# A change to a kernel

A Trainium2 kernel in Tile. Each change is traced through the code before it is run; then its result is given, and at the end why.

## The inputs

From the reference program:

~~~python
D_MODEL = 1024
BATCH = 1
SEQ = 2048
DEPTH = 1
DEC_BATCH = 8
DEC_SEQ = 4
PAST_LEN = 2048
PAGE_SIZE = 128
NSA_HEADS = 8
NSA_KV = 2
NSA_HD = 64
NSA_REP = NSA_HEADS // NSA_KV
CMP_LEN = 32
CMP_STRIDE = 16
CMP_HID = 64
SEL_BLOCK = 64
SEL_TOPN = 8
WINDOW = 512
Q_BLOCK = 128
HG_HEADS = 4
HG_DK = 128
HG_DV = 128
HG_CHUNK = 64
N_BUCKETS = 32
MAX_DIST = 128
EPS = 1e-6
NEG = -1e30
FORCED = 1e9
A_WIDTH = NSA_HEADS * NSA_HD
A_KV = NSA_KV * NSA_HD
B_WIDTH = HG_HEADS * HG_DV
B_KEY = HG_HEADS * HG_DK
SPLIT_SIZES = (A_WIDTH, 6 * A_KV, 3 * NSA_HEADS, A_WIDTH, B_KEY, B_KEY, B_WIDTH, B_WIDTH, D_MODEL, D_MODEL)
IN_COLS = sum(SPLIT_SIZES)
kernel_name = 'nsa_hgrn2_gated_hybrid_step'
_drawn_inputs = setup_inputs
def setup_inputs(seed: int = 0) -> dict:
    key = jax.random.key(seed)
    k = jax.random.split(key, 32)
    n_pages = PAST_LEN // PAGE_SIZE
    n_pool = (DEC_BATCH * n_pages * 5) // 4
    win_buf = min(WINDOW, PAST_LEN)
    def nrm(kk, shape, s):
        return jax.random.normal(kk, shape, jnp.float32) * s
    pshape = (DEPTH, n_pool, PAGE_SIZE, NSA_KV, NSA_HD)
    wshape = (DEPTH, DEC_BATCH, win_buf, NSA_KV, NSA_HD)
    page_table = jax.random.permutation(k[9], n_pool)[:DEC_BATCH * n_pages].reshape(DEC_BATCH, n_pages).astype(jnp.int32)
    return {
        'x_prompt': nrm(k[0], (BATCH, SEQ, D_MODEL), 1.0),
        'x_sample': nrm(k[1], (DEC_BATCH, DEC_SEQ, D_MODEL), 1.0),
        'cache_cmp_k': nrm(k[2], pshape, 1.0),
        'cache_cmp_v': nrm(k[3], pshape, 1.0),
        'cache_sel_k': nrm(k[4], pshape, 1.0),
        'cache_sel_v': nrm(k[5], pshape, 1.0),
        'state_win_k': nrm(k[6], wshape, 1.0),
        'state_win_v': nrm(k[7], wshape, 1.0),
        'state_hgrn': nrm(k[8], (DEPTH, DEC_BATCH, HG_HEADS, HG_DK, HG_DV), 1.0),
        'page_table': page_table,
        'norm_g': 1.0 + nrm(k[10], (DEPTH, D_MODEL), 0.02),
        'w_in': nrm(k[11], (DEPTH, D_MODEL, IN_COLS), D_MODEL ** -0.5),
        'cmp_pos_k': nrm(k[12], (DEPTH, CMP_LEN, NSA_HD), 0.5),
        'cmp_w1_k': nrm(k[13], (DEPTH, CMP_LEN * NSA_HD, CMP_HID), (CMP_LEN * NSA_HD) ** -0.5),
        'cmp_w2_k': nrm(k[14], (DEPTH, CMP_HID, NSA_HD), 1.5 * CMP_HID ** -0.5),
        'cmp_pos_v': nrm(k[15], (DEPTH, CMP_LEN, NSA_HD), 0.5),
        'cmp_w1_v': nrm(k[16], (DEPTH, CMP_LEN * NSA_HD, CMP_HID), (CMP_LEN * NSA_HD) ** -0.5),
        'cmp_w2_v': nrm(k[17], (DEPTH, CMP_HID, NSA_HD), 1.5 * CMP_HID ** -0.5),
        'rel_bias': nrm(k[18], (N_BUCKETS, NSA_HEADS), 0.5),
        'hg_lower': nrm(k[19], (DEPTH + 1, B_KEY), 1.0),
        'hg_norm_g': 1.0 + nrm(k[20], (DEPTH, B_WIDTH), 0.02),
        'w_branch_a': nrm(k[21], (DEPTH, A_WIDTH, D_MODEL), A_WIDTH ** -0.5),
        'w_branch_b': nrm(k[22], (DEPTH, B_WIDTH, D_MODEL), B_WIDTH ** -0.5),
        'w_out': nrm(k[23], (DEPTH, D_MODEL, D_MODEL), D_MODEL ** -0.5),
        'final_g': 1.0 + nrm(k[24], (D_MODEL,), 0.02),
    }
def setup_inputs(seed=0):
    import zlib
    import numpy as np
    out = dict(_drawn_inputs(seed))
    spreads = {}
    factors = {'cache_cmp_k': 3.232,
     'cache_sel_k': 4.684,
     'cache_sel_v': 3.96,
     'cmp_pos_k': 6.878,
     'rel_bias': 3.703,
     'hg_norm_g': 8.0,
     'final_g': 2.854}
    for name, (base, spread) in spreads.items():
        noise = np.random.default_rng([zlib.crc32(name.encode()), seed]).standard_normal(out[name].shape)
        drawn = base * np.exp(spread * noise) if base else spread * noise
        out[name] = __import__('jax').numpy.asarray(drawn.astype(out[name].dtype))
    for name, factor in factors.items():
        out[name] = (out[name] * factor).astype(out[name].dtype)
    return out
~~~

## The kernel

This version passes the check below. Parts that the changes do not touch are left out, as marked.

~~~python
import math
from contextlib import ExitStack
import numpy as np
import concourse.bass as bass
import concourse.tile as tile
from concourse import mybir
from concourse._compat import with_exitstack
F32 = mybir.dt.float32
F32R = mybir.dt.float32r
F16 = mybir.dt.float16
BF = mybir.dt.bfloat16
I32 = mybir.dt.int32
AF = mybir.ActivationFunctionType
OP = mybir.AluOpType
AX = mybir.AxisListType
PSUM = bass.MemoryType.PSUM
# ... lines 17 to 41 left out
def shape_constants():
# ... lines 43 to 56 left out
    for pos, win in ((pos_s[near], 0), (pos_w, 1), (pos_c, 0)):
        rel = 2048 + t - pos[None, :]
        bad = (rel < 0) | (bool(win) & (rel >= 512))
        ohs.append(((_bucket(rel)[:, None, :] == np.arange(32)[None, :, None]) & ~bad[:, None, :]).reshape(128, -1))
        msk.append(np.where(bad, NEG, 0.0))
# ... lines 62 to 83 left out
    ov = np.clip(np.minimum(cs[:, None] + 32, bs[None, :] + 64) - np.maximum(cs[:, None], bs[None, :]), 0, None) / 16
    cov = np.zeros((128, 33), np.float32)
    cov[:127] = ov
# ... lines 87 to 123 left out
def trunk_kernel(ctx: ExitStack, tc: tile.TileContext, A, O):
    nc = tc.nc
    pe, ve, ac, gp, sy = nc.tensor, nc.vector, nc.scalar, nc.gpsimd, nc.sync
    def f(ap):
        return ap.bitcast(F32)
    con = ctx.enter_context(tc.tile_pool(name="con", bufs=1))
# ... lines 130 to 135 left out
    gp.affine_select(ident, ident, pattern=[[-1, 128]], compare_op=OP.not_equal, fill=1.0, base=0, channel_multiplier=1)
    gates = con.tile([128, 17, 24], F32, name="gates")
    def dram(name, shape):
        return scr.tile(shape, F32, name=name)
    def dram16(name, shape):
        return scr.tile(shape, F16, name=name)
# ... lines 142 to 163 left out
    def pow2_scale(mx, pool, ps, tag):
# ... lines 165 to 167 left out
        ve.tensor_scalar(un, un, TINY, None, op0=OP.max)
        ui = un.bitcast(I32)
        ve.tensor_scalar(ui, ui, 0x7F800000, None, op0=OP.bitwise_and)
        ve.tensor_scalar(un, un, 2.0 ** -14, None, op0=OP.mult)
        sc = pool.tile([128, 1], F32, name=tag + "s", bufs=3)
        ve.reciprocal(sc, un)
# ... lines 174 to 178 left out
    def track(col, src, rows=128):
        t_ = con.tile([128, 1], F32, name="trk", bufs=4)
        ve.tensor_reduce(t_[:rows], src, axis=AX.X if len(src.shape) == 2 else AX.XY, op=OP.max, apply_absolute_value=True)
        ve.tensor_tensor(mxs[:rows, col:col + 1], mxs[:rows, col:col + 1], t_[:rows], op=OP.max)
    def pow2_of(c0, n, ps, name):
        if n == 1:
            pe.transpose(ps[:, 0:128], mxs[:, c0:c0 + 1].to_broadcast([128, 128]), ident)
            out = con.tile([128, 1], F32, name=name)
            ve.tensor_reduce(out, ps[:, 0:128], axis=AX.X, op=OP.max)
            ve.tensor_scalar(out, out, TINY, None, op0=OP.max)
            oi = out.bitcast(I32)
            ve.tensor_scalar(oi, oi, 0x7F800000, None, op0=OP.bitwise_and)
            return out
        pe.transpose(ps[:n, 0:128], mxs[:, c0:c0 + n], ident)
        m = con.tile([9, 1], F32, name=name + "m")[:n]
        ve.tensor_reduce(m, ps[:n, 0:128], axis=AX.X, op=OP.max)
        ve.tensor_scalar(m, m, TINY, None, op0=OP.max)
        mi = m.bitcast(I32)
        ve.tensor_scalar(mi, mi, 0x7F800000, None, op0=OP.bitwise_and)
        dg = con.tile([9, 9], F32, name=name + "d")[:n, :n]
        ve.tensor_scalar(dg, ident[:n, :n], m, None, op0=OP.mult)
        mm(ps[:, 128:128 + n], ones9[:n], dg, True, True)
        out = con.tile([128, n], F32, name=name)
        ve.tensor_copy(out, ps[:, 128:128 + n])
        return out
    def near_rsqrt(ss, pool):
        y = pool.tile([128, 8], F32, name="rsq")[:ss.shape[0], :ss.shape[1]]
        yi, si = y.bitcast(I32), ss.bitcast(I32)
        ve.tensor_scalar(yi, si, 1, None, op0=OP.arith_shift_right)
        ve.tensor_tensor(yi, magic[:ss.shape[0], :ss.shape[1]], yi, op=OP.subtract)
        z = pool.tile([128, 8], F32, name="rsz")[:ss.shape[0], :ss.shape[1]]
        for c in (1.0, 9.0 / 64):
            ve.scalar_tensor_tensor(z, y, c, y, op0=OP.mult, op1=OP.mult)
            ve.tensor_mul(z, z, ss)
            ve.scalar_tensor_tensor(z, z, -10.0 / 3, z, op0=OP.add, op1=OP.mult)
            ve.scalar_tensor_tensor(y, z, 5.0, y, op0=OP.add, op1=OP.mult)
        return y
# ... lines 216 to 218 left out
    sob = con.tile([128, 1], F32, name="sob")
# ... lines 220 to 225 left out
    def make_projections(s2, st, sb):
# ... lines 227 to 242 left out
        tps = sb.enter_context(tc.tile_pool(name="tps", bufs=1, space=PSUM))
# ... lines 244 to 262 left out
        def load_x():
            with tc.tile_pool(name="xa", bufs=2, side="right") as xa, \
                    tc.tile_pool(name="xps", bufs=2, space=PSUM, side="right") as xps:
# ... lines 266 to 268 left out
                def fetch_x():
# ... lines 270 to 273 left out
                    xts.append(xt)
# ... lines 275 to 287 left out
                ve.reciprocal(sx, unx)
                for i, (t0, r) in enumerate(rows_of):
# ... lines 290 to 300 left out
                    ve.reciprocal(y, y)
# ... lines 302 to 325 left out
        def feature(kind, c0, j0, ahead):
# ... lines 327 to 330 left out
            def run(job, t0, n):
# ... lines 332 to 341 left out
                if t0 == 0:
                    S["o"] = wr.tile([128, T], F32, name="row", bufs=ROWS)
                    if kind == "zb":
# ... lines 345 to 354 left out
                else:
                    ac.activation(o, ps, AF.Tanh, scale=neg)
                    if kind[0] == "z":
                        ve.tensor_scalar(o, o, 1.0, None, op0=OP.add)
                        ve.scalar_tensor_tensor(o, ps, S["ug"] if kind == "zb" else neg, o, op0=OP.mult, op1=OP.mult)
            def done(job):
# ... lines 361 to 371 left out
                else:
                    if kind[0] == "z":
                        track(4 if kind == "z" else 5, S["o"])
                    sy.dma_start({"qb": qb_d, "z": sz_d, "zb": zb_d, "ma": ma_d, "mb": mb_d}[kind][rows], S["o"])
            for job in jobs:
                for t0, n in CHUNKS:
                    yield from run(job, t0, n)
# ... lines 379 to 400 left out
        def token(c0, n, names, ahead):
# ... lines 402 to 404 left out
            for i, (t0, r) in enumerate(rows_of):
# ... lines 406 to 419 left out
                if names is None:
                    sy.dma_start(ib_d[t0:t0 + r, c0 - 2840:c0 - 2840 + 256], o)
                    if i in (2, 9):
                        splits.pop(0)()
                    yield 1350
                    continue
                if n > 256:
                    ac.activation(gates[:r, i, :], ps[:, 256:280], AF.Exp, scale=neg[:r])
# ... lines 428 to 448 left out
            if n > 256:
                for gt in (gates[:, :16], gates[:32, 16]):
                    ve.tensor_scalar(gt, gt, 1.0, None, op0=OP.add)
                    ve.reciprocal(gt, gt)
        def weight_max(k):
            col, w, r0 = [(col, w, r0) for col, w in ((6, "w_branch_a"), (7, "w_branch_b"), (8, "w_out")) for r0 in range(0, A[w].shape[1], 256)][k]
# ... lines 455 to 457 left out
        def scale_qk():
            pq = pow2_of(0, 2, tps.tile([128, 512], F32, name="tp"), "pq")
            ve.reciprocal(sk, pq[:, 1:2])
# ... lines 461 to 465 left out
            ve.reciprocal(sq, sk)
            ve.tensor_scalar(sq, sq, QS, None, op0=OP.mult)
            ve.reciprocal(sv, pow2_of(2, 1, tps.tile([128, 512], F32, name="tp"), "pv"))
# ... lines 469 to 498 left out
        COLS += [(kd, c0 + 256 * i, 2 * i) for kd, c0, n in (("q", 0, 2), ("f", 2328, 2), ("qb", 1816, 2), ("ib", 2840, 2), ("zb", 3352, 2),
                                                             ("z", 1304, 2), ("ma", 3864, 4), ("mb", 4888, 4)) for i in range(n)]
        def projections():
            for k, (kind, c0, j0) in enumerate(COLS):
# ... lines 503 to 507 left out
                if kind == "ib":
                    yield from token(c0, 256, None, ahead)
                elif kind in ("cmp", "sel", "win"):
                    yield from token(c0, 280 if kind == "win" else 256, (kind + "_k", kind + "_v"), ahead)
                else:
                    yield from feature(kind, c0, j0, ahead)
                if kind in ("f", "qb"):
                    for p in range(2):
                        weight_max(parts.pop(0))
# ... lines 517 to 519 left out
                if kind in ("zb", "z"):
# ... lines 521 to 524 left out
            for i in range(2):
                for c, (t0, n) in enumerate(CHUNKS):
                    yield from gate(*late[i][1:], t0, n)
                    if c == 0:
                        fetch(late[i + 1][1])
            for c in range(6):
                if c < 5:
                    yield from gate(*late[2][1:], *CHUNKS[c])
                if c == 0:
                    fetch(late[3][1])
                else:
                    yield from gate(*late[3][1:], *CHUNKS[c - 1])
                    if c != 4:
                        free.append(min(c - 1, 3))
                        yield 0
        parts, splits = list(range(8)), []
        fs_done = set()
        free = []
        state = {"credit": 0.0, "it": projections(), "spent": 0.0, "end": False, "free": free, "env": env, "fps": fps, "wf": wf, "quarter": quarter}
        def fill(ns, until=None):
            state["credit"] = state["credit"] + ns if until is None else 1e18
            while state["credit"] > 0 and (until is None or until not in fs_done):
                x = next(state["it"], None)
                if x is None:
                    state["end"] = True
                    return
                state["credit"] -= x
                state["spent"] += x
            if until is not None:
# ... lines 554 to 560 stand in the diff
            pa = st.enter_context(tc.tile_pool(name="hpa", bufs=2, space=PSUM, side="right"))
            po = st.enter_context(tc.tile_pool(name="hpo", bufs=1, space=PSUM, side="right"))
            lm = hp.tile([128, 256], F32, name="X0").rearrange("p (l t) -> p l t", l=8)
            sy.dma_start(lm, A["c_lmask"].rearrange("p (l t) -> p l t", l=8))
            lmi = hc.tile([128, 4, 32], I32, name="lmi")
            ve.tensor_copy(lmi, lm[:, 4:])
            lm4 = hc.tile([128, 4, 32], F32, name="lm4")
            ve.tensor_copy(lm4, lm[:, :4])
            ATs = []
            for i in range(4):
                ATs.append(hc.tile([128, 4, 32], F32, name=f"AT{i}"))
                ve.memset(ATs[i], 0.0)
            rst = hc.tile([128, 256], F32, name="rst")
            sy.dma_start(rst, A["c_rst"][:, :256])
            rst4 = hc.tile([128, 32], F32, name="rst4")
            sy.dma_start(rst4, A["c_rst"][:, 2048:])
            bd = hc.tile([32, 8], F32, name="bd")
            sy.dma_start(bd, A["c_bdiag"])
            NC = 256
            NJ = NC // 128
            zbp = pow2_of(5, 1, po.tile([128, 512], F32, name="ov"), "zbp")
            ve.reciprocal(sob, zbp)
            ve.tensor_scalar(sob, sob, 1024.0, None, op0=OP.mult)
            def rsqrt(ss):
                n = ss.shape[0]
                ve.tensor_scalar(ss, ss, 1.0 / 128, EPS, op0=OP.mult, op1=OP.add)
                y = hp.tile([128, 8], F32, name="rsy", bufs=3)[:n, :ss.shape[1]]
                ve.tensor_scalar(y, near_rsqrt(ss, hp), sob[:n], 9.0 / 64, op0=OP.mult, op1=OP.mult)
                return y
            def gate_scale(o_sb, y, nt):
                ve.tensor_tensor(o_sb, o_sb, y[:, :, None].to_broadcast([128, nt, 128]), op=OP.mult)
            def beside_units():
                return state["env"]["tp"]()
            def gate_out(o_sb, zt, nt, place):
                pt = beside_units()
                for j in range(nt):
                    pe.transpose(pt[:, j * 128:j * 128 + 128], o_sb[:, j], ident)
                n = nt * 128
                g = zt
                ve.tensor_mul(g[:, :n], pt[:, :n], zt[:, :n])
                gh = hp.tile([128, NC], F16, name="gh", bufs=1)
                gl = hp.tile([128, NC], F16, name="gl", bufs=1)
                ac.activation(gh[:, :n], g[:, :n], AF.Copy)
                ve.tensor_sub(gl[:, :n], g[:, :n], gh[:, :n])
                for d, x in ((obh_d, gh), (obl_d, gl)):
                    to, x = place(d, x)
                    sy.dma_start(to, x)
            WIDE = {}
            def common(h, t0, n, L):
                sfx = "" if n == NC else "_s"
                def new(name, bufs=2):
                    if n != NC and name in ("Bk", "Kd"):
                        return WIDE[name][:, :n]
                    return hp.tile([128, n], F32, name=name + sfx, bufs=bufs if n == NC or name == "E" else 1)
# ... lines 615 to 622 left out
                ve.tensor_tensor_scan(G, rst if n == NC else rst4, lf, 0.0, op0=OP.mult, op1=OP.add)
                G4 = G.rearrange("p (b i) -> p b i", i=4)
                E = new("E", bufs=2)
                ve.tensor_tensor(E.rearrange("p (b i) -> p b i", i=4), G4, G4[:, :, 1:2].to_broadcast([128, n // 4, 4]), op=OP.subtract)
                Bq = new("Bq")
                Bk = new("Bk")
                ac.activation(Bq, E, AF.Exp)
                ac.activation(Bk, E, AF.Exp, scale=-1.0)
                gp.tensor_mul(Bq, Bq, qt)
                gp.tensor_mul(Bk, Bk, kt)
                Xo = new("Xo", bufs=3)
                ac.activation(Xo, G, AF.Exp)
                gp.tensor_mul(Xo, Xo, qt)
                GL = G.rearrange("p (b i) -> p b i", i=L)
                Kd = new("Kd")
                if n == NC:
                    for b in range(n // L):
                        ac.activation(Kd[:, b * L:(b + 1) * L], GL[:, b], AF.Exp, scale=-1.0, bias=GL[:, b, L - 1:L])
                else:
                    E2 = new("E", bufs=2)
                    ve.tensor_tensor(E2.rearrange("p (b i) -> p b i", i=L), GL[:, :, L - 1:L].to_broadcast([128, n // L, L]), GL, op=OP.subtract)
                    ac.activation(Kd, E2, AF.Exp)
                gp.tensor_mul(Kd, Kd, kt)
                eG = hp.tile([128, 8], F32, name="eG" + sfx, bufs=3)[:, :n // L]
                ac.activation(eG, GL[:, :, L - 1], AF.Exp)
                return G, qt, kt, Bq, Bk, Xo, Kd, eG
            def load_z(h, t0, n):
                zt = hp.tile([128, NC], F32, name="zt", bufs=6)
                sy.dma_start(zt[:, :n], zb_d[h * 128:(h + 1) * 128, t0:t0 + n])
                return zt
            S = [None] * 4
            def factors(c, h):
                t0 = c * NC
                G, qt, kt, Bq, Bk, Xo, Kd, eG = common(h, t0, NC, 128)
                v = hp.tile([128, NJ, 128], F32, name="v", bufs=3)
                sy.dma_start(v, ib_d[t0:t0 + NC, h * 128:(h + 1) * 128].rearrange("(j p) e -> p j e", p=128))
                Xs = []
                for li, L in enumerate(LEVELS):
                    nb = NC // (2 * L)
                    Gv = G.rearrange("p (b i) -> p b i", i=2 * L)
                    ref = Gv[:, :, L - 1:L].to_broadcast([128, nb, 2 * L])
                    X = hp.tile([128, NC], F32, name=f"X{li}")
                    Xv = X.rearrange("p (b i) -> p b i", i=2 * L)
                    if nb == 2:
                        for b in range(2):
                            ac.activation(Xv[:, b], Gv[:, b], AF.Abs, scale=-1.0, bias=Gv[:, b, L - 1:L])
                    else:
                        ve.tensor_tensor(Xv, Gv, ref, op=OP.subtract)
                        ac.activation(X, X, AF.Abs)
                    ac.activation(X, X, AF.Exp, scale=-1.0)
                    gp.tensor_mul(Xv[:, :, :L], Xv[:, :, :L], kt.rearrange("p (b i) -> p b i", i=2 * L)[:, :, :L])
                    gp.tensor_mul(Xv[:, :, L:], Xv[:, :, L:], qt.rearrange("p (b i) -> p b i", i=2 * L)[:, :, L:])
                    Xs.append(X)
                return dict(Bq=Bq, Bk=Bk, Xo=Xo, Kd=Kd, eG=eG, v=v, Xs=Xs, c=c, h=h)
            def scores(u):
                pk = po.tile([128, 512], F32, name="pk").rearrange("p (a b) -> p a b", a=4)
                for j in range(NJ):
                    pe.transpose(pk[:, j], u["Kd"][:, j * 128:(j + 1) * 128], ident)
                u["kd"] = hp.tile([128, NJ, 128], F32, name="kd")
                ac.activation(u["kd"], pk[:, :NJ], AF.Copy)
                p4 = pa.tile([128, 4, 128], F32, name="p4")
                first = set()
                for j in range(NJ):
                    prod = []
                    for li, (l, r) in reversed(list(enumerate([(x, x) for x in u["Xs"][2:]] + [(u["Bk"], u["Bq"])]))):
                        for b in range(4):
                            bs = slice(j * 128 + 32 * b, j * 128 + 32 * b + 32)
                            prod.append((b, p4[32 * b:32 * b + 32, 2 * j + 1, 32 * li:32 * li + 32], l[:, bs], r[:, bs]))
                    prod = prod[4:8] + prod[:4] + prod[8:]
                    for li, L in enumerate(LEVELS[:2]):
                        X = u["Xs"][li][:, j * 128:(j + 1) * 128]
                        for s0 in range(0, 128, 2 * L):
                            for c0 in range(s0, s0 + L, 32):
                                prod.append((c0 // 32, p4[c0:c0 + 32, 2 * j, s0 + L:s0 + 2 * L], X[:, c0:c0 + 32], X[:, s0 + L:s0 + 2 * L]))
# ... lines 697 to 701 left out
                for j in range(NJ):
                    near = p4[:, 2 * j + 1].rearrange("p (l t) -> p l t", l=4)
                    AT = ATs.pop(0)
                    ATs.append(AT)
# ... lines 706 to 708 left out
                    own = hp.tile([128, 32], F32, name="own")
                    each = hp.tile([128, 4, 32], F32, name="each")
# ... lines 711 to 713 left out
                    AT = AT.rearrange("p b t -> p (b t)")
                    u["AT"].append(AT)
                    yield
            def values(u, ss):
                h, v = u["h"], u["v"]
                pu = po.tile([128, 512], F32, name="pu").rearrange("p (a b) -> p a b", a=4)
                for j in range(NJ):
                    mm(pu[:, j], u["kd"][:, j], v[:, j], j == 0, True)
                ov = po.tile([128, 512], F32, name="ov").rearrange("p (a b) -> p a b", a=4)
                for j in range(NJ):
                    tj = slice(j * 128, (j + 1) * 128)
                    mm(ov[:, j], u["AT"][j], v[:, j], j == 0, S[h] is None)
                    if S[h] is not None:
                        mm(ov[:, j], u["Xo"][:, tj], S[h], False, True)
                    Sn = hc.tile([128, 128], F32, name=f"S{h}", bufs=2)
                    if S[h] is None:
                        ve.tensor_copy(Sn, pu[:, j])
                    else:
                        ve.scalar_tensor_tensor(Sn, S[h], u["eG"][:, j:j + 1], pu[:, j], op0=OP.mult, op1=OP.add)
                    S[h] = Sn
                    if j == 0:
                        yield
                o_sb = hp.tile([128, NJ, 128], F32, name="o_sb", bufs=5)
                ac.activation(o_sb, ov[:, :NJ], AF.Copy)
                for j in range(NJ):
                    jk = hp.tile([128, 128], BF, name="jk", bufs=1)
                    ac.activation(jk, ov[:, j], AF.Square, accum_out=ss[:, h * NJ + j:h * NJ + j + 1])
                if u["c"] == NP // NC - 1:
                    sy.dma_start(O["p_hgrn"][0, 0, h], S[h])
                return o_sb
            def sample_heads():
                def zeros(name, shape):
                    t_ = hc.tile([128] + shape, F32, name=name)
                    gp.memset(t_, 0.0)
                    return t_
                for nm in ("Bk", "Kd"):
                    WIDE[nm] = zeros(nm + "_s", [128])
                v_, AT_, kd_, vm_ = zeros("vs_", [128]), zeros("ATs", [32]), zeros("kd_s", [128]), zeros("vm", [4, 128])
                oT = hc.tile([128, 4, 32], F32, name="oT")
                for h in range(4):
                    G, qt, kt, Bq, Bk, Xo, Kd, eG = common(h, 2048, 32, 4)
                    v = v_[:32]
                    sy.dma_start(v, ib_d[2048:2080, h * 128:(h + 1) * 128])
                    S0 = hp.tile([128, 8, 128], F32, name="S0", bufs=1)
                    sy.dma_start(S0, A["state_hgrn"][0, :, h].rearrange("b d e -> d b e"))
# ... lines 759 to 761 left out
                    pb = po.tile([128, 512], F32, name="pk")
                    mm(pb[:, :32], WIDE["Bk"], Bq, True, True)
                    AT = AT_[:32]
                    ve.tensor_mul(AT, pb[:32, :32], lm4[:32, 3])
                    yield
                    ov = beside_units()[:, :32]
                    mm(ov, v_, AT_, True, False)
                    for b in range(8):
                        mm(ov[:, 4 * b:4 * b + 4], S0[:, b], Xo[:, 4 * b:4 * b + 4], False, True)
                    ve.tensor_copy(oT[:, h], ov)
                    yield
                    pk = po.tile([128, 512], F32, name="pk").rearrange("p (a b) -> p a b", a=4)
                    pe.transpose(pk[:, 0], WIDE["Kd"], ident)
                    kd = kd_[:32]
                    ve.tensor_copy(kd, pk[:32, 0])
                    yield
                    Sn = S0
                    for b2 in range(2):
                        pu = beside_units().rearrange("p (a b) -> p a b", a=4)
                        mm(pu, kd_, vm_, True, True)
                        if b2 == 0:
                            masked(1)
                        for b in range(4):
                            bb = 4 * b2 + b
                            ve.scalar_tensor_tensor(Sn[:, bb], S0[:, bb], eG[:, bb:bb + 1], pu[:, b], op0=OP.mult, op1=OP.add)
                        if b2 == 0:
                            yield
                    sy.dma_start(O["s_hgrn"][0, :, h].rearrange("b d e -> d b e"), Sn)
                    yield
                pt = po.tile([128, 512], F32, name="pk")
                pe.transpose(pt[:, :128], oT.rearrange("p h t -> p (h t)"), ident)
                o_sb = hp.tile([128, NJ, 128], F32, name="o_sb", bufs=5)[:, :1]
                ss = hp.tile([128, 4 * NJ], F32, name="ss")[:, :1]
                ac.activation(o_sb[:, 0], pt[:, :128], AF.Copy)
                jk = hp.tile([128, 128], BF, name="jk", bufs=1)
                ac.activation(jk, pt[:, :128], AF.Square, accum_out=ss)
                zt = hp.tile([128, NC], F32, name="zt", bufs=6)
                def place(d, x):
                    return d[:, 2048:2080].rearrange("(h p) t -> p h t", p=128), x[:, :128].rearrange("p (h t) -> p h t", t=32)
                sy.dma_start(*place(zb_d, zt)[::-1])
                yield
                gate_scale(o_sb, rsqrt(ss), 1)
                yield
                gate_out(o_sb, zt, 1, place)
            beside = sample_heads()
            units = [(c, h) for c in range(NP // NC) for h in range(4)]
            ahead = [factors(*units[0])]
            for _ in range(12):
                yield
# ... lines 811 to 824 stand in the diff
                    ss = hp.tile([128, 4 * NJ], F32, name="ss")
                    outs = []
                u = ahead.pop(0)
                gated(0)
                if k + 2 < len(units):
                    ahead.append(factors(*units[k + 2]))
                    yield
                if k + 1 < len(units):
                    yield from scores(ahead[0])
# ... lines 834 to 849 stand in the diff
                next(beside, None)
                gated(1)
                yield
            yield from beside
    kcT, vcs = [None], [None]
    kcp = con.tile([64, 2, 128], F32, name="kcp")
    vcp = con.tile([128, 2, 64], F32, name="vcp")
    idx = con.tile([128, 8], I32, name="idx")
    idx4 = con.tile([128, 8, 4], I32, name="idx4")
    def page_index():
        with tc.tile_pool(name="pi", bufs=1) as pi:
            ptab = pi.tile([128, 8], I32, name="ptab")
            pt = A["page_table"]
            with tc.issue_after(state["x_last"][0].ins):
                for b in range(8):
                    sy.dma_start(ptab[:, b:b + 1], bass.AP(tensor=pt.tensor, offset=pt.offset + 16 * b, ap=[[1, 16], [0, 8], [1, 1]]))
            io = pi.tile([128, 1], I32, name="io")
            gp.iota(io, pattern=[[0, 1]], base=0, channel_multiplier=1)
            ve.tensor_scalar(io, io, 7, None, op0=OP.bitwise_and)
# ... lines 869 to 970 left out
    def bias_setup():
        with tc.tile_pool(name="bi", bufs=1, side="right") as bi, tc.tile_pool(name="bip", bufs=1, space=PSUM, side="right") as bip:
# ... lines 973 to 999 left out
    def sample_attention():
        with ExitStack() as st:
# ... lines 1002 to 1009 left out
            ready = []
            def fetch():
                if not jobs:
                    return
                nm, gb, c = jobs.pop(0)
# ... lines 1015 to 1020 left out
                ready.append(x)
            for _ in range(3):
                fetch()
            def cload(name, shape):
                t_ = sc_.tile(shape, F32, name="k_" + name)
# ... lines 1026 to 1036 left out
            with tc.tile_pool(name="sb", bufs=1, side="right") as sb:
# ... lines 1038 to 1069 left out
            def softmax(S, n):
# ... lines 1071 to 1075 left out
                ve.reciprocal(sm, sm)
# ... lines 1077 to 1085 left out
            def compressed(gb, X):
                bs = [4 * gb + i for i in range(4)]
                pg = sps.tile([128, 512], F32, name="ps", bufs=2)
                mm(pg[:, :24], rtok[:, gb * 128:(gb + 1) * 128], gates[:32, 16, :], True, True)
# ... lines 1090 to 1106 left out
                po_ = sps.tile([128, 512], F32, name="po")
# ... lines 1108 to 1141 left out
            def logits(gb, X):
# ... lines 1143 to 1162 left out
                for c in range(5):
                    x = ready.pop(0)
                    kts = []
                    for i in range(4):
                        kts.append(turn(x, i))
# ... lines 1168 to 1186 left out
            def outputs(gb, X):
                for br, vd in enumerate((vs_d, vw_d)):
# ... lines 1189 to 1192 left out
                    po_ = sps.tile([128, 512], F32, name="po")
# ... lines 1194 to 1209 left out
                    for c in range(nl // 4):
                        x = ready.pop(0)
# ... lines 1212 to 1232 left out
            for gb in range(2):
                yield from logits(gb, Xs[gb])
                yield from outputs(gb, Xs[gb])
            with tc.issue_after(X_last[0].ins):
                keep_windows()
    def attention_operands(st, a):
        pc_ = st.enter_context(tc.tile_pool(name="pb", bufs=1, side="right"))
        def load(name, shape, dt=F16, src=None):
            t_ = pc_.tile(shape, dt, name="h_" + name)
# ... lines 1242 to 1273 left out
    def attention_setup(st, a):
# ... lines 1275 to 1308 left out
        with tc.tile_pool(name="ps0", bufs=2, side="right") as p0, tc.tile_pool(name="ps0p", bufs=1, space=PSUM, side="right") as p0p:
            pw = pow2_of(2, 7, p0p.tile([128, 512], F32, name="pw"), "pw")
# ... lines 1311 to 1315 left out
            ve.reciprocal(soa, soa)
# ... lines 1317 to 1319 left out
            ve.reciprocal(swa, pw[:, 4:5])
            ve.scalar_tensor_tensor(swa, swa, 2.0 ** 14, soa, op0=OP.mult, op1=OP.mult)
            ve.reciprocal(swb, pw[:, 5:6])
            ve.scalar_tensor_tensor(swb, swb, 2.0 ** 14, sob, op0=OP.mult, op1=OP.mult)
            ve.tensor_tensor(tw, swa, swb, op=OP.min)
            ve.reciprocal(swo, pw[:, 6:7])
            ve.tensor_scalar(swo, swo, 2.0 ** 14, None, op0=OP.mult)
            ve.scalar_tensor_tensor(u2, tw, 2.0 * YS, swo, op0=OP.mult, op1=OP.mult)
            ve.reciprocal(u2, u2)
            ve.reciprocal(swa, soa)
            ve.tensor_mul(swa, swa, tw)
            ve.reciprocal(swb, sob)
# ... lines 1332 to 1336 left out
            ve.tensor_scalar(gates[:, :16], gates[:, :16], vsc, None, op0=OP.mult)
# ... lines 1338 to 1350 left out
    def prompt_phase(a, st, pfill, state, sw):
# ... lines 1352 to 1359 left out
        def neg_row(m, dst):
            n = m.shape[2]
            xd = XD.pop(0)
            XD.append(xd)
# ... lines 1364 to 1378 left out
        def pv(po, ph, pl, v, n, w, first, last):
            rs = [slice(r * 128, (r + 1) * 128) for r in range(4)]
            for r in range(4):
                mm(po[:, r, :w], ph[:n, rs[r]], v[:n, :w], first and r == 0, False)
                mm(po[:, r, :64], ph[:n, rs[r]], v[:n, w:w + 64], False, False)
            for r in range(4):
                mm(po[:, r, :w], pl[:n, rs[r]], v[:n, :w], False, last)
# ... lines 1386 to 1418 left out
        def max_ops(u, br, t, g):
# ... lines 1420 to 1425 left out
            def one(c, r):
# ... lines 1427 to 1431 left out
                for kt in (t, t - 1):
                    if ka <= kt < kz:
                        w0 = 0 if kt == t else 129 - FAR
                        sp_.append((a["flip"], TQ[g, t - kt][:, r, w0:], kt - ka, w0))
                if br == "w" and t >= 4 and ka <= t - 4 < kz:
                    sp_.append((a["id"], a["edgeq"], t - 4 - ka, 0))
                if br == "s":
                    runs = [(ka, kz, KA["s", g][:K, ka * 128:kz * 128])]
                else:
                    runs, x = [], ka
                    while x < kz:
                        y = min(kz, x - x % 2 + 2)
                        runs.append((x, y, KW[x // 2, g][:K, x % 2 * 128:x % 2 * 128 + (y - x) * 128]))
# ... lines 1445 to 1456 left out
        def add_part(u, po, w):
            new = "acc" not in u
            dst = pu.tile([128, 4, 64], F32, name="oacc", bufs=6) if new else pu.tile([128, 4, 64], F32, name="otmp", bufs=1)
            ve.tensor_tensor(dst, po[:, :, :64], w[:, :, None].to_broadcast([128, 4, 64]), op=OP.mult)
# ... lines 1461 to 1464 left out
        def prep(u, t, g):
# ... lines 1466 to 1480 left out
            def cpv():
                po = pmx.tile([128, 4, 128], F32, name="mx")
                pv(po, *X["p"], V["c"][:, g], 128, 97, True, True)
                rs = po[:, :, 96]
                ve.tensor_scalar(rs, rs, TINY, None, op0=OP.max)
                ve.reciprocal(rs, rs)
                w = pu.tile([128, 4], F32, name="wc")
                ve.tensor_tensor(w, rs, gates[:, t, g * 4:g * 4 + 4], op=OP.mult)
                im = pu.tile([128, 32], F32, name="im")
                for r in range(4):
                    ve.scalar_tensor_tensor(im, po[:, r, 64:96], rs[:, r:r + 1], im if r else a["sel0"][:, t], op0=OP.mult, op1=OP.add)
                add_part(u, po, w)
                m8 = pu.tile([128, 8], F32, name="m8p")
                ve.max(m8, im)
                X["rep"] = REP.pop(0)
                REP.append(X["rep"])
# ... lines 1497 to 1505 left out
        def want(t):
            for c in range(max(0, t - 4) // 2, t // 2 + 1):
                if c not in W_BUF:
                    window(c)
                    W_BUF.append(c)
# ... lines 1511 to 1518 left out
        pmx = st.enter_context(tc.tile_pool(name="pmx", bufs=3, space=PSUM, side="right"))
# ... lines 1520 to 1541 left out
        def main():
            pp = st.enter_context(tc.tile_pool(name="pp", bufs=2, side="right"))
            pso = st.enter_context(tc.tile_pool(name="pso", bufs=1, space=PSUM, side="right"))
            pmg = state["fps"]
            M = {}
# ... lines 1547 to 1562 left out
            def epilogue(u, br, t, g, po):
                rs = po[:, :, 64]
                ve.reciprocal(rs, rs)
                bi = 1 if br == "s" else 2
                w = pp.tile([128, 4], F32, name="wb")
                ve.tensor_tensor(w, rs, gates[:, t, bi * 8 + g * 4:bi * 8 + g * 4 + 4], op=OP.mult)
                add_part(u, po, w)
            LA = {}
            def finish(u, t, g, sz):
                pt = pmx.tile([128, 4, 128], F32, name="mx")
                ov = u["acc"].rearrange("p (a r) d -> p a (r d)", a=2)
                for k in range(2):
                    pe.transpose(pt[:, k], ov[:, k], ident)
# ... lines 1576 to 1612 left out
            def block(t0, n, after=None):
# ... lines 1614 to 1642 left out
                for i_, (ft, br) in enumerate(gates_):
# ... lines 1644 to 1649 left out
                    def part(i, i_=i_, ft=ft, br=br, cs=cs, prod=prod):
# ... lines 1651 to 1657 left out
                        if i == 2:
                            pr = X["all"][:, ft] if after is not None and br else M["mp"].tile([128, 256], F32, name=f"pr{br}")[:, :n]
                            ve.scalar_tensor_tensor(pr, X.pop(("sg", i_)), 1.0, X["ps"], op0=OP.add, op1=OP.mult)
# ... lines 1661 to 1669 left out
                for i0 in range(0, n, 128):
# ... lines 1671 to 1676 left out
                    for hf in range(2):
                        prod = [(y, w, kc) for kc in range(8) for y, w in ((0, 0), (0, 1), (1, 0))]
                        def part(i, hf=hf, prod=prod, r=r, i0=i0):
# ... lines 1680 to 1685 left out
                            if i == 7:
                                ve.scalar_tensor_tensor(X["x"][:, cs], X["ps"], a["u2"][:r], X["x"][:, cs], op0=OP.mult, op1=OP.add)
                                if hf == 0:
                                    X["ss"] = M["mp"].tile([128, 2], F32, name="uss")[:r]
                                ac.activation(X["ps"], X["x"][:, cs], AF.Square, accum_out=X["ss"][:, hf:hf + 1])
                        for i in range(8):
                            yield (lambda i=i, part=part: part(i)), 3 * 214, 0
                    def norm(r=r, tok=tok):
                        hx = X["x"]
                        ss = X["ss"]
                        ve.tensor_scalar(ss[:, :1], ss[:, :1], ss[:, 1:], D * EPS, op0=OP.add, op1=OP.add)
                        ss = ss[:, :1]
                        y = M["mp"].tile([128, 1], F32, name="rsq")[:r]
                        yi = y.bitcast(I32)
                        ve.tensor_scalar(yi, ss.bitcast(I32), 1, None, op0=OP.arith_shift_right)
                        ve.tensor_scalar(yi, yi, -1.0, float(0x5F3759DF), op0=OP.mult, op1=OP.add)
                        z = M["mp"].tile([128, 1], F32, name="rsz")[:r]
                        for k in range(3):
                            ve.tensor_scalar(z, y, ss, y, op0=OP.mult, op1=OP.mult)
# ... lines 1705 to 1710 left out
            for i in range(0, 14, 2):
                jobs.append((128 * min(ORDER[i:i + 2]), 256, ORDER[i:i + 2]))
# ... lines 1713 to 1719 left out
            def weight_steps():
                while R["now"] >= ws["hold"]:
# ... lines 1722 to 1729 left out
                    if ws["next"] == 9:
                        sw.close()
                        wp = st.enter_context(tc.tile_pool(name="wp", bufs=1))
                        M["mp"] = st.enter_context(tc.tile_pool(name="mp", bufs=2))
# ... lines 1734 to 1736 left out
            def fill(ns):
                if not state["end"]:
                    pfill(1750.0 / 2)
                if "g" not in M:
                    weight_steps()
                    return True
                fs["credit"] = min(fs["credit"] + ns, 4000.0)
                while fs["credit"] > 0 and R["now"] >= fs["hold"]:
                    if fs["need"] is not None and fs["need"] not in done:
                        return False
                    x = next(fs["it"], None)
                    if x is None:
                        last = len(fs["todo"]) == 1
                        if not fs["todo"] or not last and any(t not in done for t in fs["todo"][0][2]):
                            return False
                        t0, n, ts = fs["todo"].pop(0)
                        fs["it"] = block(t0, n, ts[0] if last else None)
                        continue
                    if isinstance(x, int):
                        fs["need"] = x
                        continue
                    x[0]()
                    fs["credit"] -= x[1] or 100
                    fs["spent"] += x[1]
                    fs["hold"] = R["now"] + x[2] / 1300.0
                return True
# ... lines 1763 to 1765 left out
            def run_block(i, t):
# ... lines 1767 to 1790 left out
                for x, (g, br, kt) in enumerate(tiles):
                    R["now"] += 1
                    if late and late[0][0] <= R["now"]:
                        late.pop(0)[1]()
# ... lines 1795 to 1800 left out
                    fill(per / 2)
                    new = kt == k0[br]
                    if new:
                        po = pso.tile([128, 4, 128], F32, name="po")
                    pv(po, *P.pop(x), keys(br, g, kt)[2], 128, 65, new, kt == t)
                    if kt == t:
                        epilogue(us[g], br, t, g, po)
                        if br == "s":
# ... lines 1809 to 1815 left out
                            late.append((R["now"] + 3, fin))
# ... lines 1817 to 1820 left out
                    fill(per / 2)
# ... lines 1822 to 1824 left out
            while late:
                R["now"] += 1
                if late:
                    late.pop(0)[1]()
                    if late:
                        continue
                fill(1300.0)
            R["now"] = 1e9
            while fill(4000.0):
                R["now"] += 10
        main()
    with ExitStack() as s2:
        sw, sb = ExitStack(), ExitStack()
        load_x, fill, state = make_projections(s2, sw, sb)
        def along(steps, ns):
            for _ in steps:
                fill(ns)
        with ExitStack() as sr:
            cc = sr.enter_context(tc.tile_pool(name="cc", bufs=1, side="right"))
            kcT[0] = cc.tile([128, 8, 128], F32, name="kcT")
            vcs[0] = cc.tile([128, 8, 128], F32, name="vcs")
            load_x()
            page_index()
            fill(0, ("cmp", 0))
            along(compression(range(9)), 1900.0)
            bias_setup()
            fill(0, ("q", 2))
# ... lines 1852 to 1859 stand in the diff
        next(prompt)
        along(attention_setup(s2, att), 15000.0)
        fill(0, ("ma", 6))
        sb.close()
        for _ in prompt:
            pass
_INS = ['x_prompt', 'x_sample', 'cache_cmp_k', 'cache_cmp_v', 'cache_sel_k', 'cache_sel_v', 'state_win_k', 'state_win_v',
        'state_hgrn', 'page_table', 'norm_g', 'w_in', 'cmp_pos_k', 'cmp_w1_k', 'cmp_w2_k', 'cmp_pos_v', 'cmp_w1_v',
        'cmp_w2_v', 'rel_bias', 'hg_lower', 'hg_norm_g', 'w_branch_a', 'w_branch_b', 'w_out', 'final_g']
_KV = (1, 1, 2048, 2, 64)
_SN = (1, 8, 4, 2, 64)
_OUTS = [('y_prompt', (1, 2048, 1024)), ('y_sample', (8, 4, 1024)),
         ('p_cmp_k', _KV), ('p_cmp_v', _KV), ('p_sel_k', _KV), ('p_sel_v', _KV),
         ('p_win_k', (1, 1, 512, 2, 64)), ('p_win_v', (1, 1, 512, 2, 64)), ('p_hgrn', (1, 1, 4, 128, 128)),
         ('s_cmp_k', _SN), ('s_cmp_v', _SN), ('s_sel_k', _SN), ('s_sel_v', _SN),
         ('s_win_k', (1, 8, 512, 2, 64)), ('s_win_v', (1, 8, 512, 2, 64)), ('s_hgrn', (1, 8, 4, 128, 128))]
def kernel(**inputs):
    import concourse.bacc as _bacc
    from concourse.bass_utils import run_bass_kernel_spmd as _run
    nc = _bacc.Bacc("TRN2", target_bir_lowering=False, num_devices=1)
# ... lines 1880 to 1882 left out
    for name, a in given.items():
        arrays[f"in_{name}_dram"] = a
        A[name] = nc.dram_tensor(f"in_{name}_dram", a.shape, mybir.dt.from_np(a.dtype), kind="ExternalInput").ap()
    for name, shape in _OUTS:
        O[name] = nc.dram_tensor(f"out_{name}_dram", shape, F32, kind="ExternalOutput").ap()
# ... lines 1888 to 1891 left out
~~~

## The check

Each version is built for the chip and then run in the instruction-level simulator with its race detector on. The run must end, and the outputs must be finite and agree with the reference within bounds. A version can fail by a data race, a semaphore race, a deadlock, NaN or inf, wrong values, a read of memory that it has not written, or a refusal by the build. The simulator fills memory that was never written with NaN and refuses most reads of bytes that still belong to an earlier tile. Tile gives a tile its slot at its first write; tiles of one tag take their slots in the order in which the code first writes them, while other ready work may be reordered; a deadlock over slots is found when the kernel is built.

## Change 1, to the kernel above

~~~diff
--- before.py
+++ after.py
@@ -554,7 +554,7 @@
                 state["credit"] = 0.0
         state["x_last"] = x_last
         return load_x, fill, state
-    def hgrn():
+    def hgrn(project):
         with ExitStack() as st:
             hc = st.enter_context(tc.tile_pool(name="hc", bufs=1, side="right"))
             hp = st.enter_context(tc.tile_pool(name="hp", bufs=2, side="right"))
@@ -811,14 +811,16 @@
             ahead.append(factors(*units[1]))
             yield
             yield from scores(ahead[0])
-            outs, ready = [], []
+            outs, ready, zts = [], [], []
             def gated(step):
                 if ready:
-                    o_sb, zt, y, h2, c2 = ready[0]
+                    o_sb, y, h2, c2 = ready[0]
                     if step == 0:
+                        project(0, ("zb", h2 // 2 * 2))
+                        zts.append(load_z(h2, c2 * NC, NC))
                         gate_scale(o_sb, y, NJ)
                     else:
-                        gate_out(o_sb, zt, NJ, lambda d, x: (d[h2 * 128:(h2 + 1) * 128, c2 * NC:(c2 + 1) * NC], x))
+                        gate_out(o_sb, zts.pop(0), NJ, lambda d, x: (d[h2 * 128:(h2 + 1) * 128, c2 * NC:(c2 + 1) * NC], x))
                         ready.pop(0)
             for k, (c, h) in enumerate(units):
                 if h == 0:
@@ -834,16 +836,14 @@
                 if ready:
                     gated(1)
                     yield
-                zt = load_z(h, c * NC, NC)
-                o_sb = yield from values(u, ss)
-                outs.append((o_sb, zt))
+                outs.append((yield from values(u, ss)))
                 yield
                 if k >= 6:
                     next(beside, None)
                     yield
                 if h == 3:
                     y = rsqrt(ss)
-                    ready = [(*outs[h2], y[:, h2 * NJ:(h2 + 1) * NJ], h2, c) for h2 in range(4)]
+                    ready = [(outs[h2], y[:, h2 * NJ:(h2 + 1) * NJ], h2, c) for h2 in range(4)]
             while ready:
                 gated(0)
                 yield
@@ -1852,8 +1852,8 @@
             along(sample_attention(), 2250.0)
         att = {}
         attention_operands(s2, att)
-        fill(0, ("zb", 2))
-        along(hgrn(), 1200.0)
+        fill(0, ("ib", 2))
+        along(hgrn(fill), 1550.0)
         fill(0, ("z", 2))
         fill(350.0)
         prompt = prompt_phase(att, s2, fill, state, sw)
~~~

### Trace

1. The diff, in order.
   - `def hgrn(project)`: a callable enters the generator.
   - `zts = []` is added. `gated(0)` now calls `project(0, ("zb", h2 // 2 * 2))` and then `load_z` (tag `zt`, 6 slots, reads `zb_d`). `gated(1)` pops `zts`.
   - In the unit loop, `load_z` goes away, `outs` holds only `o_sb`, and the `ready` tuples have four members.
   - At the caller, `fill(0, ("zb", 2))` becomes `fill(0, ("ib", 2))`, and `along(hgrn(), 1200.0)` becomes `along(hgrn(fill), 1550.0)`.

2. Tuples and list. `ready` is built as `(outs[h2], y[...], h2, c)` and unpacked as `o_sb, y, h2, c2`; both have four members. `outs.append((yield from values(u, ss)))` appends the `o_sb` that `values` returns. `gated(0)` appends one `zt` and `gated(1)` pops one. At k = 4 the order is gated(0), scores, gated(1), so `zts` has length 1 and then 0. The closing `while ready:` loop starts with `gated(0)`; its remainder is not in the hunk and already alternated the two steps. The list stays balanced.

3. Can `project` re-enter a running generator? `along` does `for _ in steps: fill(ns)`, so `fill` runs only while `hgrn` is suspended. Inside `hgrn`, `project` advances `state["it"]`, which is `projections()` and never calls `hgrn`. The two generators are different, and neither is resumed while it is executing. This closes.

4. Keys. `h2 // 2 * 2` gives 0, 0, 2, 2. COLS builds `(kd, c0 + 256 * i, 2 * i)` for `zb` with i in 0..1, hence j0 = 0 and 2, and the old call waited for `("zb", 2)`. Each column job covers 256 columns, which is two heads of 128 rows. Heads 0 and 1 come from j0 = 0, heads 2 and 3 from j0 = 2. If the key is already present, the `while` test is false at once and the credit returns to 0.0.

5. Is `zb_d` written before each `load_z` reads it? `done` issues `sy.dma_start({... "zb": zb_d ...}[kind][rows], S["o"])`. `project` returns only with the key in `fs_done`, so these stores are traced before the load, and the dependency is a tracked one. The line that adds the key is left out. The first trip is k = 4 with h2 = 0; the middle one is k = 6 with h2 = 2, which forces `("zb", 2)`. The last `ready` batch needs nothing new.

6. `sample_heads` also reads `zb_d[:, 2048:2080]` through `place`, without calling `project`. `beside` is first advanced at k = 6, after the `gated(0)` of that trip has forced `("zb", 2)`. Its `zb_d` read comes many yields later. The read has its data.

7. Slots of `zt`. Formerly up to five or so were live at once; now one for the gated unit plus one for the sample heads, against `bufs=6`. No slot cycle comes from here. `ib_d`, read by `factors` at the start of `hgrn`, is covered by `fill(0, ("ib", 2))`, since `ib` has j0 = 0 and 2. `lf`, `qt` and `kt` come from the `f` and `qb` columns, which stand before `ib` in COLS.

8. What else in `hgrn` depended on the removed `fill(0, ("zb", 2))`? Near its start stands, unchanged:
   `zbp = pow2_of(5, 1, po.tile(...), "zbp")`
   `ve.reciprocal(sob, zbp)`
   `ve.tensor_scalar(sob, sob, 1024.0, None, op0=OP.mult)`.
   `pow2_of(5, 1, ...)` transposes `mxs[:, 5:6]`. The printed writer of column 5 is `track(4 if kind == "z" else 5, S["o"])` in `done`, run for `zb` jobs only.

9. Order of tracing now. `fill(0, ("ib", 2))` stops once that key is in `fs_done`. COLS puts `zb` after `ib`. At most, the resume that adds the key also runs the head of the first `zb` column up to its next yield; `run` walks several `CHUNKS` before the job is done, and `track` takes the whole row tile `S["o"]` only then. The first resume of `hgrn` has no yield between its entry and `zbp`, and `along` calls `fill(1550)` only after that first yield. The read of column 5 is therefore traced before every `zb` track. Tile keeps that order: the later `track` is a write after this read, so the read sees the initial content on every schedule. That makes it neither a data race nor a matter of timing.

10. Initial content of `mxs`. Its setup is left out. `track` folds with `op=OP.max` of absolute values into the column itself, so an earlier initialisation is implied by the passing code; a maximum of magnitudes suits a zero. With 0 in the column, `ve.tensor_scalar(out, out, TINY, None, op0=OP.max)` leaves TINY, whose value is not printed but which by name and use is a guard against zero. The exponent mask keeps a power of two at or below it. `sob` becomes 1024 divided by that: around 1e33 if TINY is near 1e-30, and infinite if it is near the smallest normal.

11. Is `sob` rebuilt before use? The printed code writes it only here. `rsqrt` does `ve.tensor_scalar(y, near_rsqrt(ss, hp), sob[:n], 9.0 / 64, ...)`. At h == 3 of the first chunk (k = 3), y carries the huge factor. `gate_scale` multiplies `o_sb` by y, normalised values of order 1, giving about 1e33. The later `project` corrects column 5 but not `sob`.

12. `gate_out` for k = 4, h2 = 0: `g = pt * zt` is about 1e33 in fp32. Then `ac.activation(gh[:, :n], g[:, :n], AF.Copy)` writes an F16 tile, whose largest finite value is 65504. This overflows to inf, and `ve.tensor_sub(gl, g, gh)` gives -inf. The factor 1024 / zbp existed precisely to hold these values within fp16. Both pieces go to `obh_d` and `obl_d`, and the branch matmuls would add +inf and -inf products, which is NaN.

13. Could the fault show only as wrong finite values? That needs a TINY so large that 1024 / TINY times the gated value stays below 65504, or a cast that saturates. The first does not fit a guard; the Trainium skill does not say how the cast treats overflow. Wrong values remain the second possibility.

14. Weighing. The moved wait is sound for `zb_d` and its slots, but column 5 of `mxs` has lost its ordering, on every schedule. Nothing earlier in the change blocks the build. The forecast is inf in `gh` at the first gated unit, with NaN after it.

Verdict before the run: it produces NaN or inf (chance of passing: 4 in 100).

### Result

The version produced NaN or inf.

~~~text
NonfiniteError: gh_9486 has 32768 nonfinite elements, 100%
~~~

## Trying a fix

Steps 8 to 12 found this fault: `sob` comes from column 5 before any `zb` track. The 32768 elements of gh_9486 are 128 by NC = 256, all nonfinite. A repair must read column 5 after `("zb", 2)` and before the first `rsqrt`, whose batch carries `sob` into every gate.

~~~diff
--- before.py
+++ after.py
@@ -579,7 +579,4 @@
             NC = 256
             NJ = NC // 128
-            zbp = pow2_of(5, 1, po.tile([128, 512], F32, name="ov"), "zbp")
-            ve.reciprocal(sob, zbp)
-            ve.tensor_scalar(sob, sob, 1024.0, None, op0=OP.mult)
             def rsqrt(ss):
                 n = ss.shape[0]
@@ -843,4 +840,9 @@
                     yield
                 if h == 3:
+                    if c == 0:
+                        project(0, ("zb", 2))
+                        zbp = pow2_of(5, 1, po.tile([128, 512], F32, name="ov"), "zbp")
+                        ve.reciprocal(sob, zbp)
+                        ve.tensor_scalar(sob, sob, 1024.0, None, op0=OP.mult)
                     y = rsqrt(ss)
                     ready = [(outs[h2], y[:, h2 * NJ:(h2 + 1) * NJ], h2, c) for h2 in range(4)]
~~~

At k = 3 both `zb` columns are tracked before `sob` is formed, so the gated values regain their fp16 scale; sample heads and `attention_setup` read `sob` later. The `ov` slot is free again, because the last reads of the previous `ov` tile are already traced. The scan still starts before `zb`. The remaining risk is a slot cycle or a space limit from the interleaved projections, or a fault that the nonfinite values hid; neither is likely. Chance of passing: 88 in 100.

The patched version passed the check.

The run confirms that forming `sob` after `project(0, ("zb", 2))` cures the fault; the patched version was not run on a chip. The two edits were tested only together. Given up is part of the overlap: both `zb` columns are now forced at k = 3, so the staggered `project` in `gated(0)` finds its keys present. Applying `sob` in `gated(0)` instead could defer that wait to k = 4, so "before the first `rsqrt`" in the text of the try binds only while `rsqrt` is what applies `sob`.

## Why change 1 failed

The deciding rule comes from the code: a value read in program order before its producer is traced keeps its old content, and a later wait does not recompute what was derived from it. Before the change, `fill(0, ("zb", 2))` stood ahead of `hgrn` and protected the three `sob` lines. A chip would be harmed too (not run), since the wrong scale is in the program, whatever its cast does on overflow.

The trace in hindsight. The forecast was right. Steps 8, 9 and 11 decided it and hold. Step 10 rested on the left-out setup of `mxs` and an unprinted `TINY`. The result makes its "infinite if it is near the smallest normal" unlikely: the message names `gh`, not `sob` or `o_sb`, so those were likely finite. It also settles step 13's doubt, since the simulated values did not stay finite. Step 12's "about 1e33" is an estimate, and its NaN in the branch matmuls was not reached. Its "gives -inf" is right only where `g` is positive; where `g` is negative, `gh` would be -inf and `gl` +inf. Step 9 leaned on unprinted lines around the `fs_done` entry; the pass of the patched version fits that reading.

To carry over. When a wait that forces producers to be traced is narrowed or moved later, list every value derived from those producers, running maxima and scales included, and not only the buffers that the moved wait plainly feeds.
